# A change to a kernel

A Trainium2 kernel in Tile. Each change is traced through the code before it is run; then its result is given, and at the end why.

## The inputs

From the reference program:

~~~python
D_MODEL = 1024
BATCH = 1
SEQ = 1024
DEPTH = 1
CTX_LEN = 256
GRID_W = 64
RET_HEADS = 4
RET_DK = 128
RET_DV = 128
RET_QK = RET_HEADS * RET_DK
RET_V = RET_HEADS * RET_DV
DIFF_HEADS = 4
DIFF_HD = 64
DIFF_DV = 2 * DIFF_HD
DIFF_QK = DIFF_HEADS * 2 * DIFF_HD
DIFF_V = DIFF_HEADS * DIFF_DV
MIX_WIDTH = RET_V + DIFF_V
IN_COLS = 2 * RET_QK + 2 * RET_V + 2 * DIFF_QK + DIFF_V
D_FF = 2816
CONV_WIDTH = 3
CHUNK = 128
Q_BLOCK = 128
ROPE_BASE = 10000.0
EPS = 1e-6
GN_EPS = 1e-5
N_MOD = 6
kernel_name = "hybrid_retention_diffattn_dit_layer"
_drawn_inputs = setup_inputs
def setup_inputs(seed: int = 0) -> dict:
    key = jax.random.key(seed)
    ks = jax.random.split(key, 20)
    f32 = jnp.float32
    D = D_MODEL
    a = 5.0 + jnp.arange(RET_HEADS, dtype=f32)
    base_logit = jnp.log(2.0 ** a - 1.0)
    return {
        "x": jax.random.normal(ks[0], (BATCH, SEQ, D), f32),
        "c": jax.random.normal(ks[1], (BATCH, D), f32),
        "ctx": jax.random.normal(ks[2], (BATCH, CTX_LEN, D), f32),
        "c_ctx": jax.random.normal(ks[3], (D,), f32),
        "w_mod": jax.random.normal(ks[4], (DEPTH, D, N_MOD * D), f32) * (0.5 * D ** -0.5),
        "b_mod": jax.random.normal(ks[5], (DEPTH, N_MOD * D), f32) * 0.02,
        "norm1_g": 1.0 + 0.02 * jax.random.normal(ks[6], (DEPTH, D), f32),
        "w_in": jax.random.normal(ks[7], (DEPTH, D, IN_COLS), f32) * D ** -0.5,
        "ret_decay_logit": base_logit[None, None, :] + 0.1 * jax.random.normal(ks[8], (DEPTH, 2, RET_HEADS), f32),
        "ret_gn_g": 1.0 + 0.02 * jax.random.normal(ks[9], (DEPTH, 2, RET_V), f32),
        "diff_lambda": 0.1 * jax.random.normal(ks[10], (DEPTH, 4, DIFF_HD), f32),
        "diff_subln_g": 1.0 + 0.02 * jax.random.normal(ks[11], (DEPTH, DIFF_V), f32),
        "w_out": jax.random.normal(ks[12], (DEPTH, MIX_WIDTH, D), f32) * MIX_WIDTH ** -0.5,
        "norm2_g": 1.0 + 0.02 * jax.random.normal(ks[13], (DEPTH, D), f32),
        "w_up": jax.random.normal(ks[14], (DEPTH, D, 2 * D_FF), f32) * D ** -0.5,
        "conv_w": jax.random.normal(ks[15], (DEPTH, CONV_WIDTH, 2 * D_FF), f32) * CONV_WIDTH ** -0.5,
        "conv_b": 0.02 * jax.random.normal(ks[16], (DEPTH, 2 * D_FF), f32),
        "w_down": jax.random.normal(ks[17], (DEPTH, D_FF, D), f32) * D_FF ** -0.5,
        "final_g": 1.0 + 0.02 * jax.random.normal(ks[18], (D,), f32),
    }
def setup_inputs(seed=0):
    import zlib
    import numpy as np
    out = dict(_drawn_inputs(seed))
    spreads = {}
    factors = {'norm1_g': 6.214,
     'ret_gn_g': 8.0,
     'diff_lambda': 5.072,
     'diff_subln_g': 8.0,
     'norm2_g': 8.0,
     'conv_b': 8.0,
     'final_g': 2.903}
    for name, (base, spread) in spreads.items():
        noise = np.random.default_rng([zlib.crc32(name.encode()), seed]).standard_normal(out[name].shape)
        drawn = base * np.exp(spread * noise) if base else spread * noise
        out[name] = __import__('jax').numpy.asarray(drawn.astype(out[name].dtype))
    for name, factor in factors.items():
        out[name] = (out[name] * factor).astype(out[name].dtype)
    return out
~~~

## The kernel

This version passes the check below. Parts that the changes do not touch are left out, as marked.

~~~python
import itertools
from contextlib import ExitStack, nullcontext
import concourse.bass as bass
import concourse.tile as tile
from concourse import mybir
from concourse._compat import with_exitstack
F32 = mybir.dt.float32
F32R = mybir.dt.float32r
BF16 = mybir.dt.bfloat16
AF = mybir.ActivationFunctionType
ALU = mybir.AluOpType
AX = mybir.AxisListType
PSUM = bass.MemoryType.PSUM
DRAM = bass.MemoryType.DRAM
P = 128
D = 1024
KD = D // P
L = 1024
NT = L // P
LC = 256
NTC = LC // P
# ... lines 22 to 32 left out
COL_BMOD = 16
COL_N1 = 64
# ... lines 35 to 38 left out
NCOLS = COL_CB + 44
# ... lines 40 to 75 left out
):
    nc = tc.nc
    mm = nc.tensor.matmul
    kp = ctx.enter_context(tc.tile_pool(name="kp", bufs=1))
    edge = ctx.enter_context(tc.tile_pool(name="edge", bufs=1, side="right"))
    dr = ctx.enter_context(tc.tile_pool(name="dr", bufs=1, space=DRAM))
    cl = kp.tile([P, NCOLS], F32, name="cl")
# ... lines 83 to 104 left out
    def passes(ps, lt, rt, first, last, more=False):
        lh, ll = lt
        rh, rl = rt
        mm(ps, lh, rh, start=first, stop=False, skip_group_check=more)
        mm(ps, lh, rl, start=False, stop=False, skip_group_check=more)
        mm(ps, ll, rh, start=False, stop=last, skip_group_check=more)
# ... lines 111 to 118 left out
    M = NF // 2
    a_d = [[dr.tile([P, 2, 512], F32, name=f"ad{i}_{m}") for m in range(M)] for i in range(3)]
    a_d.append([dr.tile([P, 2, 512], F32, name=f"ad3_{m}") for m in range((M + 1) // 2)])
# ... lines 122 to 126 left out
    with ExitStack() as p1:
        pctx = p1.enter_context(ExitStack())
        first = ExitStack()
        xr = first.enter_context(tc.tile_pool(name="xr", bufs=1, side="right"))
        hp = p1.enter_context(tc.tile_pool(name="hp", bufs=1))
        psx = p1.enter_context(ExitStack())
        pst = psx.enter_context(tc.tile_pool(name="pst1", bufs=3, space=PSUM, side="right"))
        psl = p1.enter_context(ExitStack())
        ps_a = psl.enter_context(tc.tile_pool(name="psa1", bufs=2, space=PSUM))
        psbS = psx.enter_context(ExitStack())
        ps_b = psbS.enter_context(tc.tile_pool(name="psb1", bufs=3, space=PSUM))
        banks = dict(mm=itertools.cycle([ps_b] * 3 + [ps_a] * 2))
        def mm_tile(name):
            return next(banks["mm"]).tile([P, 512], F32, name=name, tag="mm")
        def tr_tile(shape, name):
            return next(banks["tr"]).tile(shape, F32, name=name, tag="tr")
        ev = p1.enter_context(tc.tile_pool(name="ev", bufs=2))
        wp = p1.enter_context(tc.tile_pool(name="wp", bufs=5))
        hT = [[hp.tile([P, KD, 512], F32R, name=f"hT{a}{i}") for i in range(2)] for a in range(2)]
        xs0 = [xr.tile([P, D], F32, name=f"xs{t}") for t in range(4)]
        cT = []
        sm = hp.tile([P, 16], F32, name="sm")
        mcol = hp.tile([P, KD, 2, 2], F32, name="mcol")
        csil = hp.tile([P, KD, 2], F32, name="csil")
        nc.scalar.activation(csil.rearrange("p k t -> p (k t)"), cl[:, COL_C : COL_C + 16], AF.Silu)
        def split_slice(src, pool):
            raw = wr.tile([P, 2, 512], F32, name="raw")
            nc.sync.dma_start(out=raw, in_=src)
            whi = pool.tile([P, 2, 512], F32R, name="whi")
            wlo = pool.tile([P, 2, 512], F32R, name="wlo")
            nc.scalar.copy(whi, raw)
            nc.vector.tensor_tensor(out=wlo, in0=raw, in1=r32(whi), op=ALU.subtract)
            return whi, wlo
        def stream_parts(b):
            sl = []
            def more():
                kk = len(sl)
                sl.append(split_slice(w_in[b][:, 2 * kk : 2 * kk + 2, :], m2p if (b, kk) in ((5, 1), (2, 3)) else wp))
            def get(k, c0, c1):
                return tuple(t[:, k % 2, c0:c1] for t in sl[k // 2])
            return get, more
        def stream_block(b):
            get, more = stream_parts(b)
            for _ in range(KD // 2):
                more()
            return get
        rp = p1.enter_context(tc.tile_pool(name="rp", bufs=1))
        late = p1.enter_context(ExitStack())
        wr = late.enter_context(tc.tile_pool(name="wr", bufs=2))
        def lat_lhs(t, k):
            return tuple(hT[a][t // 4][:, k, (t % 4) * P : (t % 4 + 1) * P] for a in range(2))
        def ctx_lhs(t, k):
            return tuple(cT[a][:, k, t * P : (t + 1) * P] for a in range(2))
# ... lines 180 to 190 left out
        def dv_row(c):
            return dv_d[c * P : (c + 1) * P, :].rearrange("p (h e) -> p h e", h=H)
        class Pair:
            def __init__(self, n):
                self.h, self.g = divmod(n, NT // 2)
                self.qk = rt.tile([P, 2, 2, P], F32, name="qk")
                nc.sync.dma_start(out=self.qk, in_=rqk_d[self.h][:, :, 2 * self.g * P : (2 * self.g + 2) * P].rearrange("p i (s l) -> p i s l", s=2))
            def score(self):
# ... lines 199 to 202 left out
                nc.gpsimd.tensor_tensor(out=self.qq, in0=self.qk[:, 0].unsqueeze(2).to_broadcast(over), in1=qd[:, self.h].unsqueeze(1).to_broadcast(over), op=ALU.mult)
                pc = tr_tile([P, 2, P], "pc2")
                for s in range(2):
                    mm(pc[:, s, :], self.qk[:, 1, s, :], self.qk[:, 0, s, :], start=True, stop=True)
                self.sc = rt.tile(over, F32, name="sc")
                nc.vector.tensor_tensor(out=self.sc, in0=pc.unsqueeze(2).to_broadcast(over), in1=dec[:, self.h].unsqueeze(1).to_broadcast(over), op=ALU.mult)
            def output(self, s):
                if s == 0:
                    self.po = tr_tile([P, 2, 2, P], "po")
                for d in range(2):
                    mm(self.po[:, s, d, :], self.sc[:, s, d, :], self.v[:, s, :], start=True, stop=False)
                    mm(self.po[:, s, d, :], self.qq[:, s, d, :], states_at[self.h][d][:, 2 * self.g + s, :], start=False, stop=True)
            def squares(self):
                self.o = rt.tile([P, 2, 2, P], F32, name="o")
                nc.scalar.copy(self.o, self.po)
# ... lines 218 to 221 left out
                nc.scalar.activation(self.ss, self.ss, AF.Identity, bias=geps)
                nc.gpsimd.tensor_tensor(out=self.ss, in0=self.ss, in1=mhalf[:, :4], op=ALU.pow)
            def gate(self):
                for i in range(4):
                    o = self.o[:, i // 2, i % 2, :]
                    nc.vector.scalar_tensor_tensor(out=o, in0=o, scalar=self.ss[:, i : i + 1], in1=gn[:, i % 2, self.h * P : (self.h + 1) * P], op0=ALU.mult, op1=ALU.mult)
                self.y = rt.tile([P, 2, P], F32, name="y")
                nc.gpsimd.tensor_tensor(out=self.y, in0=self.o[:, :, 0, :], in1=self.o[:, :, 1, :], op=ALU.add)
                last_y[:] = [nc.gpsimd.tensor_tensor(out=self.y, in0=self.y, in1=self.sg, op=ALU.mult)]
            def turn(self):
# ... lines 232 to 235 left out
                nc.scalar.copy(yr[:, 0], pt)
# ... lines 237 to 240 left out
        def states(heads):
# ... lines 242 to 246 left out
            def load_until(n):
                for i in range(len(kvs), min(n, len(seq))):
                    h, d, g, _ = seq[i]
                    kvs.append(kvs[-1] if g == 0 and d == 1 else load_kv(h, g, "kvs", 0))
# ... lines 251 to 256 left out
            yield
            ahead = scaled_keys(0)
            for i, (h, d, g, cs) in enumerate(seq):
                if i % len(one) == 0:
                    states_at[h] = [rt.tile([P, NT, P], F32, name=f"S{e}") for e in range(2)]
# ... lines 262 to 267 left out
                for c in cs:
                    mm(pu[:, c, :], ks[:, c, :], kv[:, 1, c, :], start=True, stop=True)
                for c in cs:
                    made[d] += 1
                    k = made[d] if made[d] >= 0 else NT - 1
                    dst = states_at[h][d][:, NT - 1 - k if d else k, :]
                    if last[d] is None:
                        nc.vector.tensor_copy(dst, pu[:, c, :])
                    else:
                        nc.vector.scalar_tensor_tensor(out=dst, in0=last[d], scalar=cd[:, d * H + h : d * H + h + 1], in1=pu[:, c, :], op0=ALU.mult, op1=ALU.add)
                    last[d] = dst
                yield
        def outputs():
            n_pairs, per_head = H * NT // 2, NT // 2
            pairs, more = {}, states((2, 3))
            for n in range(-2, n_pairs + 2):
# ... lines 284 to 290 left out
                if n == per_head - 1 or forming and n % 2 == 0:
                    next(more)
                yield
                if 0 <= n < n_pairs:
                    pairs[n].output(0)
                yield
                if forming:
                    next(more)
                yield
# ... lines 300 to 302 left out
                yield
                if 0 <= n - 1 < n_pairs:
                    pairs[n - 1].gate()
                if forming:
                    next(more)
                yield
                if 0 <= n - 2 < n_pairs:
                    pairs[n - 2].turn()
                yield
        side = {"g": iter(()), "rate": 0.0, "due": 0.0}
        def tick():
            side["due"] += side["rate"]
            while side["due"] >= 1.0:
                side["due"] -= 1.0
                next(side["g"], None)
        def beside(g, rate, due=0.0):
            for _ in side["g"]:
                pass
            side.update(g=g, rate=rate, due=due)
        def natural(wget, lhs, tiles, finish):
            for t in tiles:
                pt = mm_tile("pn")
                for k in range(KD):
                    passes(pt, lhs(t, k), wget(k, 0, 512), k == 0, k == KD - 1)
                    tick()
                finish(t, pt)
        def store_to(dst, func=AF.Copy, scale=1.0, c0=0, center=False):
            def fin(t, pt):
                st = ev.tile([P, 4, P], F32, name="st")
                nc.scalar.activation(st.rearrange("p h e -> p (h e)"), pt, func, scale=scale)
                if center:
                    mu = ev.tile([P, 32], F32, name="mu")[:, 0:4]
                    nc.vector.tensor_reduce(out=mu, in_=st, axis=AX.X, op=ALU.add)
                    nc.vector.tensor_scalar(out=mu, in0=mu, scalar1=1.0 / P, scalar2=None, op0=ALU.mult)
                    nc.vector.tensor_tensor(out=st, in0=st, in1=mu.unsqueeze(2).to_broadcast([P, 4, P]), op=ALU.subtract)
                nc.sync.dma_start(out=dst(c0 + t), in_=st)
            return fin
        def split_store(src, dst):
            n = src.shape[-1]
            hl = ev.tile([P, 2, 512], F32R, name="xhl")
            nc.scalar.copy(hl[:, 0, :n], src)
            nc.vector.tensor_tensor(out=hl[:, 1, :n], in0=src, in1=r32(hl[:, 0, :n]), op=ALU.subtract)
            nc.sync.dma_start(out=dst.rearrange("p m a l -> (p m) a l"), in_=r32(hl[:, :, :n]))
        def rotated(pt, dst, rtab, blk, scale, col0, h, hf):
# ... lines 347 to 351 left out
            nc.vector.scalar_tensor_tensor(out=xa, in0=pt, scalar=scale, in1=cs, op0=ALU.mult, op1=ALU.mult)
            nc.vector.tensor_tensor(out=xb, in0=xb, in1=sn, op=ALU.mult)
            nc.vector.tensor_tensor(out=xa, in0=xa, in1=xb, op=ALU.add)
            c0 = col0 + hf * 512
            if blk == 32:
                split_store(xa, dst[h][:, :, :, c0 : c0 + 512])
            else:
                nc.sync.dma_start(out=dst[h][:, c0 : c0 + 512], in_=xa)
            return xa
        def natural_copy(xa, h, hf):
            pk = pst.tile([P, 4, P], F32, name="pk", tag="tr")
# ... lines 363 to 365 left out
            nc.scalar.copy(st, pk)
            for i in range(2):
                nc.sync.dma_start(out=kvg_d[1 + 2 * hf + i][:, h, 0], in_=st[:, 2 * i : 2 * i + 2, :])
        def transposed(wget, dst, rtab, blk, scale, col0, order, nat=False):
            todo = None
            for h, hf in order:
                pt = mm_tile("pl")
                for k in range(KD):
                    passes(pt, wget(k, h * P, (h + 1) * P), tuple(hT[a][hf][:, k, :] for a in range(2)), k == 0, k == KD - 1)
                    tick()
                    if todo and k == KD - 2:
                        natural_copy(*todo)
                xa = rotated(pt, dst, rtab, blk, scale, col0, h, hf)
# ... lines 379 to 381 left out
        def modulations2():
            def load(n):
                wt = m2p.tile([P, D], F32, name="wm2", bufs=4)
                tc.keep_in_program_order(nc.sync.dma_start(out=wt, in_=w_mod2[n // KD, n % KD]))
                return wt
            wts, acc, done = [], None, None
            for n in range(4 * KD + 3):
                if n < 4 * KD:
                    wts.append(load(n))
                i, k = divmod(n - 3, KD)
                if k == 0 and n >= 3:
                    done, acc = acc, m2p.tile([P, D], F32, name="macc", bufs=2)
                    nc.gpsimd.memset(acc, 0.0)
                    tc.keep_in_program_order(nc.sync.dma_start(out=acc[0:1, :], in_=rows[:, R_BMOD + (2 + i) * D : R_BMOD + (3 + i) * D]))
                if n >= 3:
                    nc.vector.scalar_tensor_tensor(out=acc, in0=wts.pop(0), scalar=csil[:, k, 0:1], in1=acc, op0=ALU.mult, op1=ALU.add)
                if k == 3 and i > 0:
                    turned_sums(i - 1, done)
                yield
            yield
            yield
            turned_sums(3, acc)
        def turned_sums(i, acc):
            if i in (0, 3):
                dst = g1_d if i == 0 else g2_d
                for n in range(2):
                    pg = pst.tile([P, 512], F32, name="pg", tag="tr")
                    mm(pg, ones, acc[:, n * 512 : (n + 1) * 512], start=True, stop=True)
                    st = ev.tile([P, 512], F32, name="st")
                    nc.scalar.copy(st, pg)
                    nc.sync.dma_start(out=dst[:, n * 512 : (n + 1) * 512], in_=st)
            else:
                pg = pst.tile([P, KD, 2], F32, name="pg2", tag="tr")
                for d in range(KD):
                    mm(pg[:, d, :], acc[:, d * P : (d + 1) * P], ones[:, 0:2], start=True, stop=True)
                if i == 1:
                    nc.vector.tensor_copy(m2[:, 0, :], pg[:, :, 0])
                else:
                    nc.vector.tensor_scalar(out=m2[:, 1, :], in0=pg[:, :, 0], scalar1=1.0, scalar2=None, op0=ALU.add)
                    nc.vector.tensor_tensor(out=m2[:, 1, :], in0=m2[:, 1, :], in1=cl[:, COL_N2 : COL_N2 + KD], op=ALU.mult)
        by_head = [(h, hf) for h in range(H) for hf in range(2)]
        m2c = p1.enter_context(ExitStack())
        with ExitStack() as p0:
            xp = p0.enter_context(tc.tile_pool(name="xp", bufs=1))
            cz = xp.tile([P, KD, 32], F32, name="cz")
            nc.gpsimd.memset(cz, 0.0)
            nc.vector.tensor_copy(cz[:, :, 0:2], csil)
            fold = xp.tile([P, 2], F32, name="fold")
            nc.vector.tensor_tensor(out=fold, in0=ident[:, 0:2], in1=ident[:, 32:34], op=ALU.add)
            for g in (64, 96):
# ... lines 432 to 460 stand in the diff
                rsqrt(sm[:, col : col + 1], sm[:, col : col + 1], 1.0 / D, EPS, 1)
                nc.vector.tensor_scalar(out=xt, in0=xt, scalar1=sm[:, col : col + 1], scalar2=None, op0=ALU.mult)
            def modulate(tiles, d, who, hi, lo):
                n = len(tiles) * P
                pt = pst.tile([P, 512], F32, name="pt", tag="tr")
                for i, t in enumerate(tiles):
                    nc.tensor.transpose(pt[:, i * P : (i + 1) * P], t[:, d * P : (d + 1) * P], ident)
                sh = mcol[:, d, 0, who : who + 1]
                a = mcol[:, d, 1, who : who + 1]
                nc.scalar.activation(hi, pt[:, :n], AF.Identity, scale=a, bias=sh)
                tmp = xp.tile([P, 512], F32, name="tmp", bufs=2)
# ... lines 472 to 545 stand in the diff
        lg = rc.tile([P, 8], F32, name="lg")
        dec = rc.tile([P, H, 2, P], F32, name="dec")
        qd = rc.tile([P, H, 2, P], F32, name="qd")
        kd = rc.tile([P, H, 2], F32, name="kd")
        cd = rc.tile([P, 8], F32, name="cd")
        geps = rc.tile([P, 1], F32, name="geps")
        nc.vector.memset(geps, GN_EPS * P)
# ... lines 553 to 559 stand in the diff
        for h in range(H):
            pt = mm_tile("pc")
            for k in range(KD):
                passes(pt[:, :LC], wg(k, h * P, (h + 1) * P), tuple(cT[a][:, k, :] for a in range(2)), k == 0, k == KD - 1)
            split_store(pt[:, :LC], dk_d[h][:, :, :, 0:LC])
        transposed(wg, dk_d, rtab, 32, 1.0, LC, by_head[1:])
        with tc.tile_pool(name="rc0", bufs=1) as r0:
            lp = r0.tile([P, 4, 64], F32, name="lp")
            nc.sync.dma_start(out=lp.rearrange("p a b -> p (a b)"), in_=rows[0, R_LAM : R_LAM + 256].partition_broadcast(P))
            nc.sync.dma_start(out=lg, in_=rows[0, R_DEC : R_DEC + 8].partition_broadcast(P))
            mk = r0.tile([P, 2, P], F32, name="mk")
            for dst, c0, n in ((dec, K_REL, H * 2 * P), (qd, K_Q, H * 2 * P), (mk, K_M, 2 * P)):
                nc.sync.dma_start(out=dst, in_=consts[:, c0 : c0 + n].rearrange("p (h d l) -> p h d l", d=2, l=P) if dst is not mk else consts[:, c0 : c0 + n].rearrange("p (d l) -> p d l", d=2))
            nc.sync.dma_start(out=kd, in_=consts[:, K_K : K_K + 2 * H].rearrange("p (h d) -> p h d", d=2))
            nc.sync.dma_start(out=gn, in_=rows[0, R_GN : R_GN + 1024].rearrange("(d e) -> d e", d=2).partition_broadcast(P))
            lpm = r0.tile([P, 2, 64], F32, name="lpm")
            nc.vector.tensor_tensor(out=lpm, in0=lp[:, 0:4:2, :], in1=lp[:, 1:4:2, :], op=ALU.mult)
            ls = r0.tile([P, 2], F32, name="ls")
            nc.vector.tensor_reduce(out=ls, in_=lpm, axis=AX.X, op=ALU.add)
            nc.scalar.activation(ls, ls, AF.Exp)
            nc.vector.tensor_scalar(out=nlam, in0=ls[:, 1:2], scalar1=ls[:, 0:1], scalar2=LAMBDA_INIT, op0=ALU.subtract, op1=ALU.subtract)
            nc.vector.tensor_scalar(out=subg, in0=cl[:, COL_SUB : COL_SUB + H], scalar1=(1.0 - LAMBDA_INIT) * SQP, scalar2=None, op0=ALU.mult)
            ez = r0.tile([P, 8], F32, name="ez")
            zz = r0.tile([P, 8], F32, name="zz")
            z2 = r0.tile([P, 8], F32, name="z2")
            acc = r0.tile([P, 8], F32, name="acc")
            nc.vector.tensor_scalar(out=ez, in0=lg, scalar1=-1.0, scalar2=None, op0=ALU.mult)
            nc.vector.tensor_tensor(out=ez, in0=ez, in1=lg, op=ALU.min)
            nc.scalar.activation(ez, ez, AF.Exp)
            nc.vector.tensor_scalar(out=zz, in0=ez, scalar1=2.0, scalar2=None, op0=ALU.add)
            nc.vector.reciprocal(zz, zz)
            nc.vector.tensor_tensor(out=zz, in0=zz, in1=ez, op=ALU.mult)
            nc.vector.tensor_tensor(out=z2, in0=zz, in1=zz, op=ALU.mult)
            nc.vector.memset(acc, 1.0 / 19.0)
            for m in range(17, 0, -2):
                nc.vector.tensor_tensor(out=acc, in0=acc, in1=z2, op=ALU.mult)
                nc.vector.tensor_scalar(out=acc, in0=acc, scalar1=1.0 / m, scalar2=None, op0=ALU.add)
            nc.vector.tensor_tensor(out=acc, in0=acc, in1=zz, op=ALU.mult)
            nc.vector.tensor_scalar(out=lg, in0=lg, scalar1=0.0, scalar2=None, op0=ALU.min)
            nc.vector.scalar_tensor_tensor(out=lg, in0=acc, scalar=-2.0, in1=lg, op0=ALU.mult, op1=ALU.add)
            nc.vector.tensor_scalar(out=gn, in0=gn, scalar1=SQP, scalar2=None, op0=ALU.mult)
            nc.scalar.activation(cd, lg, AF.Exp, scale=float(P))
            for h in range(H):
                for d in range(2):
                    l1 = lg[:, d * H + h : d * H + h + 1]
                    nc.scalar.activation(dec[:, h, d, :], dec[:, h, d, :], AF.Exp, scale=l1)
                    nc.vector.tensor_tensor(out=dec[:, h, d, :], in0=dec[:, h, d, :], in1=mk[:, d, :], op=ALU.mult)
# ... lines 607 to 609 left out
        natural(wg, ctx_lhs, range(NTC), store_to(kvg_row(1), center=True))
        natural(wg, lat_lhs, range(NT), store_to(kvg_row(1), c0=NTC, center=True))
        wg = stream_block(1)
        natural(wg, ctx_lhs, range(NTC), store_to(kvg_row(0), scale=RET_SCALE))
        beside(iter(()), 0.0)
        pctx.close()
        m2c.close()
        rtab = load_rope(0)
        rtx = p1.enter_context(ExitStack())
        rt = rtx.enter_context(tc.tile_pool(name="rt", bufs=2, side="right"))
        transposed(wg, [q[:, 1] for q in rqk_d], rtab, 64, RET_SCALE, 0, by_head, True)
        wg = stream_block(3)
        psbS.close()
# ... lines 623 to 625 left out
        banks.update(mm=itertools.cycle([ps_a, ps_a, mm2]), tr=itertools.cycle([pst] * 3 + [tr2] * 2))
        beside(states((0, 1)), 21 / 62, 0.7)
        natural(wg, lat_lhs, range(NT), store_to(kvg_row(2), func=AF.Silu, c0=NTC))
        wg = stream_block(0)
        beside(outputs(), 1.35, -18.0)
# ... lines 631 to 634 left out
        beside(iter(()), 0.0)
        rtx.close()
        late.close()
        psx.close()
        banks["mm"] = itertools.repeat(ps_a)
        alv, alp, alk, al, alpad, alq = [aload.enter_context(tc.tile_pool(name=f"al{nm}", bufs=2, side="right", reuse_waits="tile")) for nm in ("v", "p", "k", "", "pad", "q")]
        pss = {m: aload.enter_context(tc.tile_pool(name=f"pss{m}", bufs=1, space=PSUM, side="right", reuse_waits="tile")) for m in (1, 0)}
        alpad.tile([P, 1024], F32, name="alpad", bufs=1)
        n_units = NT * H
        units = {}
        class Unit:
            def __init__(self, i):
                self.h, self.qt = divmod(i, NT)
# ... lines 648 to 651 left out
            def scores(self, m):
                self.pa[m] = pss[m].tile([P, 1536], F32, name="pA")
                qs = slice(self.qt % 4 * P, (self.qt % 4 + 1) * P)
                for c0, c1 in ((0, 512), (512, 1024), (1024, LK)):
                    for i in range(2):
                        mm(self.pa[m][:, c0:c1], self.q[:, m, i, qs], self.k[:, m, c0:c1], start=(i == 0), stop=(i == 1))
            def least(self, m):
                nc.vector.tensor_reduce(out=self.mt[:, m : m + 1], in_=self.pa[m][:, :LK], axis=AX.X, op=ALU.min)
            def exp(self, m):
                self.p[m] = alp.tile([P, LK], F32, name=f"p{m}")
                nc.scalar.activation(self.p[m], self.pa[m][:, :LK], AF.Exp, scale=-1.0, bias=self.mt[:, m : m + 1], accum_out=self.s[:, m : m + 1])
            def ratio(self):
                self.r = al.tile([P, 32], F32, name="r")[:, 0:1]
                nc.vector.reciprocal(self.r, self.s[:, 1:2])
                nc.vector.scalar_tensor_tensor(out=self.r, in0=self.r, scalar=self.s[:, 0:1], in1=nlam, op0=ALU.mult, op1=ALU.mult)
            def combine(self):
                nc.vector.scalar_tensor_tensor(out=self.p[0], in0=self.p[1], scalar=self.r, in1=self.p[0], op0=ALU.mult, op1=ALU.add)
# ... lines 669 to 672 left out
            def turned(self, g):
                if self.aT is None:
                    self.aT = at.tile([P, NKT, P], F32, name="aT")
                n = min(4, NKT - 4 * g)
                nc.scalar.copy(self.aT[:, 4 * g : 4 * g + n, :], self.pt[g][:, :n, :])
            def values(self, g):
                if g == 0:
                    self.pv = psa.tile([P, P], F32, name="pv", tag="s", bufs=2)
                for c in range(4 * g, min(4 * g + 4, NKT)):
                    mm(self.pv, self.aT[:, c, :], self.v[:, c, :], start=(c == 0), stop=(c == NKT - 1))
            def out(self):
                self.o = at.tile([P, P], F32, name="oa")
                nc.scalar.copy(self.o, self.pv)
            def square(self):
# ... lines 687 to 690 left out
                nc.gpsimd.tensor_tensor(out=self.e, in0=self.s[:, 0:1], in1=self.s[:, 0:1], op=ALU.mult)
            def rstd(self):
                nc.vector.scalar_tensor_tensor(out=self.ss, in0=self.e, scalar=EPS * P, in1=self.ss, op0=ALU.mult, op1=ALU.add)
# ... lines 694 to 702 left out
            def low(self):
                nc.vector.scalar_tensor_tensor(out=self.lo, in0=self.py, scalar=self.gain, in1=r32(self.hi), op0=ALU.mult, op1=ALU.subtract)
# ... lines 705 to 708 left out
        def load(i):
            h, qt = divmod(i, NT)
# ... lines 711 to 729 left out
        for i in range(3):
            with tc.issue_after(last_y[0].ins):
                fore.append(load(i))
# ... lines 733 to 738 left out
        psl.close()
# ... lines 740 to 743 left out
    yT = [[p.tile([P, KD, 512], F32R, name=f"yT{a}{i}") for i, p in enumerate((ypa, ypb))] for a in range(2)]
    ctx_wo = ctx.enter_context(ExitStack())
    wo = ctx_wo.enter_context(tc.tile_pool(name="wo", bufs=1))
    g1 = wo.tile([P, D], F32, name="g1")
    def out_weights(n, sl, eng=nc.sync, low=nc.vector, lag=0):
        raws = []
        for k in range(KD + lag):
            if k < KD:
                raw = wo.tile([P, 512], F32, name="woraw", bufs=4)
                eng.dma_start(out=raw, in_=w_out[n][:, k, :])
                raws.append(raw)
            yield
            if k >= lag:
                whi = wo.tile([P, 512], F32R, name="wohi", bufs=9)
                wlo = wo.tile([P, 512], F32R, name="wolo", bufs=9)
                nc.scalar.copy(whi, raws[k - lag])
                low.tensor_tensor(out=wlo, in0=raws[k - lag], in1=r32(whi), op=ALU.subtract)
                sl.append((whi, wlo))
    wo_first = []
    wo_gen = out_weights(0, wo_first, nc.gpsimd, nc.gpsimd, 2)
    with ExitStack() as p2:
        at = p2.enter_context(tc.tile_pool(name="at", bufs=2))
# ... lines 766 to 768 left out
        for n in range(n_units + 8):
# ... lines 770 to 775 left out
            if n in (8, 10, 12, 14):
                a, i = divmod(n // 2 - 4, 2)
# ... lines 778 to 785 left out
            if n + 3 < n_units:
                after = units[n - 5].pool_ins if n >= 5 else last_va[0]
                with tc.issue_after(after.ins):
                    fore.append(load(n + 3))
        in_order(start)
    aload.close()
    ctx_r = ctx.enter_context(ExitStack())
    wst = ctx_r.enter_context(tc.tile_pool(name="wst", bufs=2, side="right"))
    wop = ctx_r.enter_context(tc.tile_pool(name="wop", bufs=6, side="right"))
    psA = ctx_r.enter_context(tc.tile_pool(name="psA", bufs=4, space=PSUM))
    def split_op(src):
        hi = wop.tile([P, 4, P], F32R, name="whi")
        lo = wop.tile([P, 4, P], F32R, name="wlo")
        nc.scalar.copy(hi, src)
        nc.vector.tensor_tensor(out=lo, in0=src, in1=r32(hi), op=ALU.subtract)
        return hi, lo
    def raw_load(name, src, pool=None):
        o = (pool or wst).tile([P, KD, P], F32, name=name)
        nc.sync.dma_start(out=o, in_=src)
        return o
    def product(ps, op, tt, first):
        hi, lo = op
        for k in range(4):
            passes(ps, (hi[:, k, :], lo[:, k, :]), (tt[0][:, k, :], tt[1][:, k, :]), first and k == 0, k == 3, not first)
# ... lines 810 to 812 left out
    x1hp = rawp.enter_context(tc.tile_pool(name="x1h", bufs=1, side="right"))
    rwp = rawp.enter_context(tc.tile_pool(name="rwp", bufs=1, side="right"))
    pstS = ExitStack()
    pst = pstS.enter_context(tc.tile_pool(name="pst3", bufs=2, space=PSUM, side="right"))
    x1lS = ExitStack()
    x1lp = x1lS.enter_context(tc.tile_pool(name="x1l", bufs=1, side="right"))
    xo = x1lS.enter_context(tc.tile_pool(name="xo", bufs=1, side="right"))
    x1 = [(x1lp if t < 4 else x1hp).tile([P, D], F32, name=f"x1_{t}") for t in range(NT)]
    raw0 = rwp.tile([P, KD, 512], F32, name="raw0")
    sm2 = rwp.tile([P, 64], F32, name="sm2")
    for t in range(NT):
        nc.sync.dma_start(out=x1[t], in_=x[t * P : (t + 1) * P, :])
    def norm2(t):
        nc.sync.dma_start(out=x1_d[t], in_=x1[t])
        sq = xo.tile([P, D], BF16, name="sq2")
        nc.scalar.activation(sq, x1[t], AF.Square, accum_out=sm2[:, t : t + 1])
        rsqrt(sm2[:, t : t + 1], sm2[:, t : t + 1], 1.0 / D, EPS, 1)
        nc.vector.tensor_scalar(out=x1[t], in0=x1[t], scalar1=sm2[:, t : t + 1], scalar2=None, op0=ALU.mult)
    def turned(hf, d, raw, on_act):
        pt = pst.tile([P, 512], F32, name="pt3", tag="tr")
# ... lines 833 to 861 left out
    with ExitStack() as p3:
        ps = p3.enter_context(tc.tile_pool(name="ps3", bufs=2, space=PSUM))
        for n in range(2):
# ... lines 865 to 867 left out
            for t in range(NT):
# ... lines 869 to 872 left out
                dst = x1[t][:, n * 512 : (n + 1) * 512]
# ... lines 874 to 920 left out
        return (next(bank_cycle) if pool is None else pool).tile([P, 512], F32, name=name, tag="bank")
# ... lines 922 to 939 left out
    chain, second, first, fifth, third = {}, {}, {}, {}, {}
# ... lines 941 to 959 left out
    beside(iter(()), 0.0)
    tmpS.close()
    rawp.close()
    bank_cycle = itertools.cycle([psC] * 2 + [psB] * 2 + [psA] * 4)
    with ExitStack() as p4:
        up = p4.enter_context(tc.tile_pool(name="up", bufs=2, side="right", reuse_waits="tile"))
        def conv(u, idx):
            w = [cl[:, COL_CW + i * 44 + idx : COL_CW + i * 44 + idx + 1] for i in range(3)]
            t = up.tile([P, L], F32, name="tconv", bufs=4)
            nc.scalar.activation(t, u, AF.Identity, scale=w[1], bias=cl[:, COL_CB + idx : COL_CB + idx + 1])
            nc.vector.scalar_tensor_tensor(out=t[:, 1:], in0=u[:, : L - 1], scalar=w[0], in1=t[:, 1:], op0=ALU.mult, op1=ALU.add)
            nc.vector.scalar_tensor_tensor(out=t[:, : L - 1], in0=u[:, 1:], scalar=w[2], in1=t[:, : L - 1], op0=ALU.mult, op1=ALU.add)
            return t
        third_b = p4.enter_context(tc.tile_pool(name="third_b", bufs=1, side="right", reuse_waits="tile"))
        raws.append(up_load(NSUM))
        held = {}
        def down_operands(j, g):
            m, odd = divmod(j, 2)
# ... lines 978 to 987 left out
            nc.vector.tensor_tensor(out=s21[:, 1, :], in0=held["hi"], in1=hi, op=ALU.add)
# ... lines 989 to 992 left out
        class Block:
# ... lines 994 to 998 left out
            def begin(self):
# ... lines 1000 to 1006 left out
                self.ua = first[j] if j in first else first_sum(self.chain, second[j])
                self.ub = up.tile([P, L], F32, name="ub")
            def middle(self):
                j = self.j
                product(self.chain, self.op("p6"), T2, False)
                nc.scalar.copy(self.ua[:, 512:], self.chain)
                if j < NSUM:
                    self.third, self.fifth = third[j], fifth[j]
                    nc.vector.tensor_tensor(out=self.ua[:, 512:], in0=self.fifth, in1=self.ua[:, 512:], op=ALU.add)
# ... lines 1016 to 1019 left out
                nc.scalar.copy(self.ub[:, 512:], self.chain)
                nc.vector.tensor_tensor(out=self.ub[:, 512:], in0=self.fifth, in1=self.ub[:, 512:], op=ALU.add)
            def end(self):
# ... lines 1023 to 1025 left out
                nc.vector.tensor_tensor(out=self.ua[:, 512:], in0=self.third, in1=self.ua[:, 512:], op=ALU.add)
                nc.scalar.copy(self.ub[:, :512], self.chain)
            def gated(self):
# ... lines 1029 to 1031 left out
                nc.vector.tensor_tensor(out=ta, in0=ta, in1=tb, op=ALU.mult)
                down_operands(self.j, ta)
        last = None
        for j in range(NF):
            if NSUM < j + 1 < NF:
                raws.append(up_load(j + 1))
            blk = Block(j)
            blk.begin()
            if last is not None:
# ... lines 1041 to 1045 left out
        C = 512
# ... lines 1047 to 1051 left out
        def step(pd, a, b, first, last, more=False, ts=range(4)):
            for t in ts:
                passes(pd[t], tuple(g[:, t * P : (t + 1) * P] for g in a), b, first, last, more)
        c1 = [bank(f"c1_{t}", psB if t < 2 else psC) for t in range(4)]
        c2 = [bank(f"c2_{t}", psA) for t in range(4)]
        for m in range(2):
            pa = flat(raw_load("wra", a_d[0][m].rearrange("p c (a b) -> p (c a) b", b=P)))
            pb = wst.tile([P, KD, P], F32, name="wrb")
# ... lines 1060 to 1065 left out
    ctx_t.close()
    ctx_y.close()
    ctx_ya.close()
    with ExitStack() as p5:
        dop = p5.enter_context(tc.tile_pool(name="dop", bufs=2, side="right", reuse_waits="tile"))
        fin = p5.enter_context(tc.tile_pool(name="fin", bufs=1, side="right", reuse_waits="tile"))
        wres = p5.enter_context(tc.tile_pool(name="wres", bufs=1, reuse_waits="tile"))
        slots = itertools.cycle(("wra", "wrb"))
        def a_pair(i, m, n=2, alone=False):
            raw = raw_load(next(slots), a_d[i][m].rearrange("p c (a b) -> p (c a) b", b=P)) if n == 2 else wst.tile([P, KD, P], F32, name=next(slots))
            if n == 1:
                nc.sync.dma_start(out=raw[:, 0:4, :], in_=a_d[i][m][:, 0, :].rearrange("p (a b) -> p a b", b=P))
            raw = flat(raw)[:, : n * C]
            if alone:
                return [split1(raw[:, c * C : (c + 1) * C]) for c in range(n)]
            o = dop.tile([P, 2, 2 * C], F32R, name="ghl")
            nc.scalar.copy(o[:, 0, : n * C], raw)
            nc.vector.tensor_tensor(out=o[:, 1, : n * C], in0=raw, in1=r32(o[:, 0, : n * C]), op=ALU.subtract)
# ... lines 1084 to 1104 left out
        acc = [fin.tile([P, D], F32, name=f"acc{t}") for t in range(NT)]
        g2bc = fin.tile([P, D], F32, name="g2bc")
        nc.sync.dma_start(out=g2bc, in_=g2_d)
        fg = fin.tile([P, D], F32, name="fg")
        nc.sync.dma_start(out=fg, in_=rows[0, R_FG : R_FG + D].partition_broadcast(P))
        sm4 = fin.tile([P, NT, 2], F32, name="sm4")
        halves = [slice(0, C), slice(C, D)]
        def keep(pd, r, c):
            for t in range(4):
                nc.scalar.copy(acc[4 * r + t][:, halves[c]], pd[t])
        def add_to(pd, r, c):
            for t in range(4):
                dst = acc[4 * r + t][:, halves[c]]
                nc.vector.tensor_tensor(out=dst, in0=pd[t], in1=dst, op=ALU.add)
        def residual(t, c, src=None):
            xt = fin.tile([P, C], F32, name="x1t", bufs=4)
            nc.sync.dma_start(out=xt, in_=x1_d[t][:, halves[c]])
            dst = acc[t][:, halves[c]]
            nc.vector.tensor_tensor(out=dst, in0=dst if src is None else src, in1=g2bc[:, halves[c]], op=ALU.mult)
            nc.vector.tensor_tensor(out=dst, in0=dst, in1=xt, op=ALU.add)
            jk = fin.tile([P, C], BF16, name="jk", bufs=2)
            nc.scalar.activation(jk, dst, AF.Square, accum_out=sm4[:, t, c : c + 1])
        def rstd(t):
            nc.vector.tensor_tensor(out=sm4[:, t, 0:1], in0=sm4[:, t, 0:1], in1=sm4[:, t, 1:2], op=ALU.add)
            rsqrt(sm4[:, t, 0:1], sm4[:, t, 0:1], 1.0 / D, EPS, 1)
        def scaled(t, c0, c1_):
            x_ = acc[t][:, c0:c1_]
            nc.vector.scalar_tensor_tensor(out=x_, in0=x_, scalar=sm4[:, t, 0:1], in1=fg[:, c0:c1_], op0=ALU.mult, op1=ALU.mult)
# ... lines 1133 to 1150 left out
        for m in range(M):
# ... lines 1152 to 1156 left out
            nc.scalar.copy(hi, W[m, 1, 0])
            less(lo, W[m, 1, 0], r32(hi))
            T4s.append((hi, lo))
        add_to(c1, 1, 1)
        add_to(c2, 0, 1)
        def rows_before(m):
            if m < 4:
                residual(m, 1)
                rstd(m)
                scaled(m, 0, D)
                residual(4 + m, 1)
                dst = acc[4 + m][:, C:]
                nc.vector.tensor_tensor(out=dst, in0=dst, in1=fg[:, C:], op=ALU.mult)
# ... lines 1170 to 1199 left out
    for kind, hd in ((0, 128), (1, 64)):
        nf = hd // 4
        inv = np.power(f(10000.0), -np.arange(nf, dtype=f) / f(nf)).astype(f)
        ang = np.concatenate([row[:, None] * inv, col[:, None] * inv], axis=-1)
        cs, sn = np.cos(ang).astype(f).T, np.sin(ang).astype(f).T
        cs, sn = (np.repeat(t, P // hd, axis=0) for t in (cs, sn))
        rope[:, kind, 0] = np.concatenate([cs, cs], axis=0)
        rope[:, kind, 1] = np.concatenate([-sn, sn], axis=0)
    return k, rope.transpose(0, 1, 2, 3)
def lay_out(inputs):
    import numpy as np
    a = {k: np.asarray(v) for k, v in inputs.items()}
    def col(v):
        return v.reshape(-1, P).T
    c2 = np.stack([col(a["c"].reshape(-1)), col(a["c_ctx"].reshape(-1))], axis=-1).reshape(P, 16)
    cols = np.concatenate(
        [c2, col(a["b_mod"][0]), col(a["norm1_g"][0]), col(a["norm2_g"][0]), col(a["diff_subln_g"][0]),
         col(a["conv_w"][0].reshape(-1)), col(a["conv_b"][0])], axis=1)
    rows = np.concatenate(
        [a["b_mod"][0], a["ret_gn_g"][0].reshape(-1), a["final_g"].reshape(-1),
         a["ret_decay_logit"][0].reshape(-1), a["diff_lambda"][0].reshape(-1)])[None, :]
    consts, rope = shape_constants()
    def kmajor(w, nb):
        k, n = w.shape
        return w.reshape(k // P, P, nb, n // nb).transpose(2, 1, 0, 3)
    w_in = kmajor(a["w_in"][0], 7)
    pairs = w_in[4:6].reshape(2, P, KD, H, 2, 64).swapaxes(4, 5)
    w_in = np.concatenate([w_in[:4], pairs.reshape(2, P, KD, 512), w_in[6:]])
    arrays = {
        "x": a["x"][0],
        "ctxt": a["ctx"][0],
        "cols": cols,
# ... lines 1232 to 1238 stand in the diff
        "w_up": kmajor(a["w_up"][0], 2 * NF),
        "w_down": a["w_down"][0].reshape(NF, P, D),
    }
    return {k: np.ascontiguousarray(v) for k, v in arrays.items()}
def kernel(**inputs):
    import concourse.bacc as bacc
    from concourse.bass_utils import run_bass_kernel_spmd
    arrays = lay_out(inputs)
    nc = bacc.Bacc("TRN2", target_bir_lowering=False, num_devices=1)
    args = [nc.dram_tensor(n, v.shape, mybir.dt.from_np(v.dtype), kind="ExternalInput").ap() for n, v in arrays.items()]
    out = nc.dram_tensor("out_0_dram", (L, D), F32, kind="ExternalOutput").ap()
    with tile.TileContext(nc) as tc:
        kernel_body(tc, *args, out)
    r = run_bass_kernel_spmd(nc, [arrays], core_ids=[0])
    return r.results[0]["out_0_dram"].reshape(1, L, D)
~~~

## The check

Each version is built for the chip and then run in the instruction-level simulator with its race detector on. The run must end, and the outputs must be finite and agree with the reference within bounds. A version can fail by a data race, a semaphore race, a deadlock, NaN or inf, wrong values, a read of memory that it has not written, or a refusal by the build. The simulator fills memory that was never written with NaN and refuses most reads of bytes that still belong to an earlier tile. Tile gives a tile its slot at its first write; tiles of one tag take their slots in the order in which the code first writes them, while other ready work may be reordered; a deadlock over slots is found when the kernel is built. The race detector takes semaphore waits and drains, with what follows from them, as order. Queue order serves between TensorE's matmuls and transposes, except in the row-tile case below; on another engine it does not order a compute instruction's write after an earlier compute instruction's read, whatever the distance. It also counts as data races, when nothing orders them, two engines on one PSUM bank and 32-partition quadrant, reads included; two matmuls from different row tiles of one tiling mode into one bank and quadrant; and two Pool instructions in which different Q7 cores both read or both write the same 16 partitions, the cores being counted from each operand's start partition. A wait on an engine's compute instruction covers its earlier compute instructions. Most reads of SBUF or PSUM bytes last written under another tensor's name are refused, padding included.

## Change 1, to the kernel above

~~~diff
--- before.py
+++ after.py
@@ -432,29 +432,22 @@
                 nc.vector.tensor_tensor(out=fold, in0=fold, in1=ident[:, g : g + 2], op=ALU.add)
             bsc = xp.tile([P, KD], F32, name="bsc", bufs=7)
             nc.vector.tensor_scalar(out=bsc, in0=cl[:, COL_BMOD + 8 : COL_BMOD + 16], scalar1=1.0, scalar2=None, op0=ALU.add)
-            def mod_part(i, q, between=None):
-                if q == 0:
-                    mods[i] = mm_tile("pr")
-                raw = []
-                for kk in (2 * q, 2 * q + 1):
-                    raw.append(xp.tile([P, 2, 512], F32, name="wt", tag="xt", bufs=5))
-                    nc.sync.dma_start(out=raw[-1], in_=w_mod[i][:, 2 * kk : 2 * kk + 2, :])
-                    if between is not None and kk % 2 == 0:
-                        between()
+            def mod_load(d, q):
+                wt = xp.tile([P, 4, 2 * P], F32, name="wt", bufs=5)
+                nc.sync.dma_start(out=wt, in_=w_mod[d][:, 4 * q : 4 * q + 4, :])
+                wts[d, q] = wt
+            def mod_part(d, q):
+                wt = wts.pop((d, q))
                 for g in range(4):
-                    mm(mods[i][32 * g : 32 * g + 32, :], cz[:, 4 * q + g, :], raw[g // 2][:, g % 2, :], start=(q == 0), stop=(q == 1))
-            def mod_columns(i):
-                d0, s = 4 * (i // 2), 1 - i % 2
-                rw = xp.tile([P, 512], F32, name="rw", bufs=2)
-                nc.scalar.copy(rw, mods[i])
-                pm = pst.tile([P, 4, 2], F32, name="pm", tag="tr")
-                for j in range(4):
+                    mm(mods[32 * g : 32 * g + 32, d % 2], cz[:, 4 * q + g, :], wt[:, g, :], start=(q == 0), stop=(q == 1))
+            def mod_columns(d):
+                rw = xp.tile([P, 2 * P], F32, name="rw", bufs=2)
+                nc.scalar.copy(rw, mods[:, d % 2])
+                pm = pst.tile([P, 2, 2], F32, name="pm", tag="tr")
+                for j in range(2):
                     mm(pm[:, j, :], rw[:, j * P : (j + 1) * P], fold, start=True, stop=True)
-                dst = mcol[:, d0 : d0 + 4, s, :]
-                bias = bsc[:, d0 : d0 + 4] if s else cl[:, COL_BMOD + d0 : COL_BMOD + d0 + 4]
-                nc.vector.tensor_tensor(out=dst, in0=pm, in1=bias.unsqueeze(2).to_broadcast([P, 4, 2]), op=ALU.add)
-                if s:
-                    nc.vector.tensor_tensor(out=dst, in0=dst, in1=cl[:, COL_N1 + d0 : COL_N1 + d0 + 4].unsqueeze(2).to_broadcast([P, 4, 2]), op=ALU.mult)
+                nc.vector.tensor_scalar(out=mcol[:, d, 1, :], in0=pm[:, 1, :], scalar1=bsc[:, d : d + 1], scalar2=cl[:, COL_N1 + d : COL_N1 + d + 1], op0=ALU.add, op1=ALU.mult)
+                nc.vector.tensor_scalar(out=mcol[:, d, 0, :], in0=pm[:, 0, :], scalar1=cl[:, COL_BMOD + d : COL_BMOD + d + 1], scalar2=None, op0=ALU.add)
             def normalize(xt, col):
                 sq = xp.tile([P, D], BF16, name="sq", bufs=1)
                 nc.scalar.activation(sq, xt, AF.Square, accum_out=sm[:, col : col + 1])
@@ -472,74 +465,87 @@
                 nc.vector.tensor_scalar(out=tmp[:, :n], in0=pt[:, :n], scalar1=a, scalar2=sh, op0=ALU.mult, op1=ALU.add)
                 eng = nc.gpsimd if d % 2 else nc.vector
                 eng.tensor_tensor(out=lo, in0=tmp[:, :n], in1=r32(hi), op=ALU.subtract)
-            mods = {}
+            mods, wts = mm_tile("pr").rearrange("p (a b) -> p a b", a=2), {}
             wget, more = stream_parts(6)
+            xc = []
+            xs1 = [xp.tile([P, D], F32, name=f"xs1_{t}") for t in range(4)]
             def load_row(t):
-                nc.sync.dma_start(out=xs0[t], in_=x[t * P : (t + 1) * P, :])
-            def first_latents(half):
-                for d in range(4 * half, 4 * half + 4):
-                    modulate(xs0, d, 0, hT[0][0][:, d, :], hT[1][0][:, d, :])
+                nc.sync.dma_start(out=xs0[t] if t < 4 else xs1[t - 4], in_=x[t * P : (t + 1) * P, :])
+            def latents(half, d):
+                modulate((xs0, xs1)[half], d, 0, hT[0][half][:, d, :], hT[1][half][:, d, :])
             def part_products(t, k):
                 passes(part[t], lat_lhs(t, k), wget(k, 0, 512), k == 0, k == KD - 1)
                 tick()
-            def other_rows():
-                xc, xs = [], []
-                for t in range(NTC):
-                    xc.append(xp.tile([P, D], F32, name=f"xc{t}"))
-                    nc.sync.dma_start(out=xc[t], in_=ctxt[t * P : (t + 1) * P, :])
-                for t in range(4, 8):
-                    xs.append(xp.tile([P, D], F32, name="xt", tag="xt", bufs=5))
-                    nc.sync.dma_start(out=xs[-1], in_=x[t * P : (t + 1) * P, :])
+            def second_rows():
+                for t in range(4):
+                    normalize(xs1[t], 6 + t)
+                    yield
+                for d in range(KD):
+                    latents(1, d)
+                    yield
+            def ctx_rows():
                 for t in range(NTC):
                     normalize(xc[t], t)
-                    yield
-                for t in range(4, 8):
-                    normalize(xs[t - 4], 2 + t)
                     yield
                 for d in range(KD):
                     modulate(xc, d, 1, cT[0][:, d, :], cT[1][:, d, :])
                     yield
-                for d in range(KD):
-                    modulate(xs, d, 0, hT[0][1][:, d, :], hT[1][1][:, d, :])
-                    yield
             store = store_to(dv_row, c0=NTC)
-            for i in range(2):
-                for q in range(2):
-                    t = 2 * i + q
-                    mod_part(i, q, lambda: load_row(t))
-                    normalize(xs0[t], 2 + t)
-                    if i:
-                        more()
-                mod_columns(i)
-            mod_part(2, 0)
-            first_latents(0)
+            mod_load(0, 0)
+            for t in range(3):
+                load_row(t)
+            mod_load(0, 1)
+            load_row(3)
+            more()
+            for n in range(2, 5):
+                mod_load(*divmod(n, 2))
+            for q in range(2):
+                mod_part(0, q)
+            mod_load(2, 1)
+            for t in range(4):
+                normalize(xs0[t], 2 + t)
+            mod_columns(0)
+            latents(0, 0)
+            for q in range(2):
+                mod_part(1, q)
+            mod_columns(1)
+            latents(0, 1)
+            more()
             part = [mm_tile("pn") for _ in range(4)]
-            for k in range(4):
-                for t in range(4):
-                    part_products(t, k)
-                if k == 0:
-                    mod_part(2, 1)
-                    mod_columns(2)
-                if k == 1:
-                    mod_part(3, 0)
-                if k == 2:
-                    mod_part(3, 1)
-                    mod_columns(3)
-            more()
-            more()
-            first_latents(1)
-            first.close()
-            cp = pctx.enter_context(tc.tile_pool(name="cp", bufs=1, side="right"))
-            cT.extend(cp.tile([P, KD, LC], F32R, name=f"cT{a}") for a in range(2))
-            beside(other_rows(), 0.9, 0.0)
-            for ts in ((0, 1), (2,), (3,)):
-                for k in range(4, KD):
-                    for t in ts:
-                        part_products(t, k)
-                for t in ts:
-                    store(t, part[t])
-            side["rate"] = 0.6
-            natural(wget, ctx_lhs, range(NTC), store_to(dv_row))
+            for k in range(KD):
+                n = k + 2
+                if k == 5:
+                    beside(second_rows(), 0.9)
+                if k == 6:
+                    first.close()
+                    cp = pctx.enter_context(tc.tile_pool(name="cp", bufs=1, side="right"))
+                    cT.extend(cp.tile([P, KD, LC], F32R, name=f"cT{a}") for a in range(2))
+                    for t in range(NTC):
+                        xc.append(xp.tile([P, D], F32, name="xc", tag="wt", bufs=5))
+                        nc.sync.dma_start(out=xc[t], in_=ctxt[t * P : (t + 1) * P, :])
+                if n + 1 < KD:
+                    for q in range(2):
+                        mod_load(n + 1, q)
+                if k in (1, 2):
+                    load_row(2 * k + 2)
+                    load_row(2 * k + 3)
+                if k in (1, 3):
+                    more()
+                part_products(0, k)
+                if n < KD:
+                    mod_part(n, 0)
+                part_products(1, k)
+                if n < KD:
+                    mod_part(n, 1)
+                part_products(2, k)
+                if n < KD:
+                    mod_columns(n)
+                    latents(0, n)
+                part_products(3, k)
+            for t in range(4):
+                store(t, part[t])
+            beside(ctx_rows(), 0.7)
+            natural(wget, lat_lhs, range(4, 6), store)
             beside(iter(()), 0.0)
         rc = late.enter_context(tc.tile_pool(name="rc", bufs=1))
         gn = rc.tile([P, 2, 512], F32, name="gn")
@@ -553,7 +559,8 @@
         m2p = m2c.enter_context(tc.tile_pool(name="m2p", bufs=1))
         pad(m2p, 128)
         rtab = load_rope(1)
-        natural(wget, lat_lhs, range(4, NT), store)
+        natural(wget, lat_lhs, range(6, NT), store)
+        natural(wget, ctx_lhs, range(NTC), store_to(dv_row))
         wg = stream_block(5)
         beside(modulations2(), 37 / 156)
         transposed(wg, dk_d, rtab, 32, 1.0, LC, by_head[:1])
@@ -1232,7 +1239,7 @@
         "rows": rows,
         "consts": consts,
         "rope": rope,
-        "w_mod": kmajor(a["w_mod"][0][:, : 2 * D], 4)[[2, 0, 3, 1]],
+        "w_mod": kmajor(a["w_mod"][0][:, : 2 * D].reshape(D, 2, KD, P).transpose(0, 2, 1, 3).reshape(D, 2 * D), KD),
         "w_mod2": a["w_mod"][0][:, 2 * D :].reshape(KD, P, 4, D).transpose(2, 0, 1, 3),
         "w_in": w_in,
         "w_out": kmajor(a["w_out"][0], 2),
~~~

### Trace

1. Hunks in order.
 - Hunk 1 replaces four `mods[i]` PSUM tiles by one `mods` viewed as [P, 2, 256]. `wt` becomes [P, 4, 256] with its own tag and bufs=5. `rw` becomes [P, 256], `pm` [P, 2, 2], and `mcol` is written per d.
 - Hunk 2 reorders loads and products. It adds `xs1` (four [P, D] tiles), places `xc` in tag "wt", moves `first.close()` to k == 6, and splits `other_rows` into `second_rows` and `ctx_rows`.
 - Hunk 3 leaves latent tiles 6, 7 and the context product for after `p0`.
 - Hunk 4 changes the host layout of `w_mod`.

2. Does the host layout match? Columns `[: 2 * D]` are shift then scale. The `reshape(D, 2, KD, P).transpose(0, 2, 1, 3)` gives column order (d, s, p), and `kmajor(..., KD)` gives [8, 128, 8, 256]. So `w_mod[d][:, 4 * q : 4 * q + 4, :]` is [P, 4, 256], equal to `wt`. Within a block, columns 0..127 are shift and 128..255 scale. The old order `[2, 0, 3, 1]` with `s = 1 - i % 2` had the same meaning: blocks 2 and 3 are scale. The arithmetic follows: `mcol[:, d, 1, :]` = (pm[1] + bsc) * norm1 with bsc = bias + 1, and `mcol[:, d, 0, :]` = pm[0] + bias. The formula is preserved.

3. Are the new operands legal? `tensor_scalar` takes one PSUM tensor `pm[:, 1, :]` and two [P, 1] fp32 pointer scalars of one dtype, and writes fp32 SBUF. The matmul has K=128, M=32, N=256, into partitions 32g: column tiles of one row tile. The page on the vector engine allows two pointer scalars if their dtypes agree, which they do.

4. Do written-bits break with two halves in one bank? `mods` is 512 fp32, a whole bank. The PSUM page of the Trainium skill says a first matmul clears the bits of the bank for the quadrants it writes. For d=0: q=0 starts in quadrants 0..3, then q=1 adds, then `mod_columns(0)` reads half 0. Only then does d=1, q=0 clear the bits again, leaving the data. In the loop, `mod_part(n, 0)` and `mod_part(n, 1)` are separated only by `part_products(1, k)`, which writes another bank. No start falls inside another open group of that bank. n=7 goes to half 1 likewise. All 128 partitions of the half are written before `nc.scalar.copy(rw, mods[:, d % 2])`.

5. Can ScalarE read half 0 while TensorE writes half 1? Both touch one bank, so an unordered pair would collide. They are slices of one tile, and Tile serializes same-bank accesses by two engines within a tensor. `mod_part(d + 1, 0)` therefore waits for the copy of d. There is no conflict, only lost overlap.

6. PSUM slots. The cycle is b, b, b, a, a. `mods` takes b; `part` takes b, b, a, a: all five are live through the loop. `pm` and `pt` use `pst`, 3 banks, so 8 in all. The next `mm_tile`, for latent tile 4, is in ps_b and needs the slot of `mods`, last read at `mod_columns(7)` (k=5). Tile 5 needs part[0], read by `store(0, part[0])`, already written in the code. No cycle results. The later phase of the cycle shifts (11 tiles instead of 14), but those users take tiles one at a time.

7. "wt" slots, 5. Loads (0,0), (0,1), then `divmod(n, 2)` for 2..4 gives (1,0), (1,1), (2,0). The sixth, (2,1), comes after `mod_part(0, *)`. At k=0 loads (3,0), (3,1) take the slots of (0,1), (1,0), both consumed above. At k=2, n=4, live tiles are (4,0), (4,1), (5,0), (5,1). At k=4 d=7 is loaded; at k=5 `n + 1 < KD` fails. At k=6 two `xc` tiles follow d=7, after all `mod_part` calls. Each `wts.pop` finds its key. `xc` is 4 KiB, the slot's size, and its DMA fills it.

8. Weight slices. `more()` runs once, once again before `part`, and at k=1 and k=3. k=0..3 use sl[0], sl[1]; k=4,5 use sl[2]; k=6,7 use sl[3], made at k=3. Four of five wp slots are held until the context product; `stream_block(5)` comes after it and puts kk=1 in m2p, so it waits on earlier readers only.

9. Is `hT` ready? d=0 and 1 are made before the loop; `latents(0, n)` with n = k + 2 precedes use at k = n. d=7 is made at k=5, so `first.close()` at k=6 follows the last use of `xs0`; `cT` then takes the freed 16 KiB through Tile's dependencies.

10. Side work. `second_rows` starts at k=5 with rate 0.9: three steps at k=5 (normalizations only), 7 by the end of k=6, 10 by k=7. Its first `latents(1, 0)` runs at k=6, after `mcol` for d=7. Rows 4..7 are loaded at k=1 and k=2 (`load_row(2 * k + 2)` gives 4, 5, then 6, 7). The rest is drained by `beside(ctx_rows(), 0.7)`, before `natural(..., range(4, 6), store)` reads `hT[a][1]`. `ctx_rows` is drained inside `p0`, so `cT` is complete before the moved context product, and `cp` stays open until `pctx.close()`. `sm` columns 0..9 stay distinct.

11. Destinations. `store` writes dv rows 2..9 for t = 0..7; `store_to(dv_row)` writes 0 and 1. Each is written once.

12. Space. `xp` now holds cz 1024, fold 32, bsc 224, wt 20480, xs1 16384, rw 2048, sq 2048, tmp 4096: 46336 bytes. It grew by about 6 KiB, and the lower pools are partly unprinted. A comparison is possible: after `p0`, the same stack base carries rc (at least 12416: gn, dec, qd and small ones), m2p (whi and wlo 8192, wm2 16384, macc 8192) and rc0 (about 2752), together at least 47936 bytes, with the 16 KiB `cp` on the right where `xr` of 16 KiB stood. The unchanged later phase is larger, so `xp` fits where that did.

13. Could the queues lock? DVE's `mcol` write for d waits on `pm`, which waits on `rw`, which waits on `mod_part(d, 1)`, which waits on its load; each stands earlier in the code. Slot waits also point backwards.

14. Forecast: no fault is found. The riskiest access is the ScalarE read of one half of `mods` beside TensorE writes of the other. It is closed by `nc.scalar.copy(rw, mods[:, d % 2])` being on the same tile, in code order between the two groups. The remaining doubt is unprinted lines and space.

Verdict before the run: it passes the check (chance of passing: 87 in 100).

### Result

The version passed the check. It also gave the right result on a Trainium2 chip.

## Why change 1 passed

A near version deadlocked:

~~~text
DeadlockException: Deadlock detected!
Tile pr_403 (needed by I-404, InstMatmult from kernel.py::444) is waiting for a slot of tag 'mm' of pool 'psa1' (bufs=2); all of that tag's slots are held by pn_301, pn_302.
Tile wt_486 (needed by I-487, InstDMACopy from kernel.py::437) is waiting for a slot of tag 'wt' (without tag= or offset=, a tile's tag is its name) of pool 'xp' (bufs=5); all of that tag's slots are held by wt_345, wt_347, wt_394, wt_396, wt_484.
Tile rtab0_2045 (needed by I-2047, InstDMACopy from kernel.py::183) is waiting for a slot of tag 'rtab0' (without tag= or offset=, a tile's tag is its name) of pool 'rp' (bufs=1); all of that tag's slots are held by rtab0_839.
[cut]
~~~

From that version to this one:

~~~diff
--- before.py
+++ after.py
@@ -438,12 +438,10 @@
                 wts[d, q] = wt
             def mod_part(d, q):
-                if q == 0:
-                    mods[d] = mm_tile("pr")
                 wt = wts.pop((d, q))
                 for g in range(4):
-                    mm(mods[d][32 * g : 32 * g + 32, : 2 * P], cz[:, 4 * q + g, :], wt[:, g, :], start=(q == 0), stop=(q == 1))
+                    mm(mods[32 * g : 32 * g + 32, d % 2], cz[:, 4 * q + g, :], wt[:, g, :], start=(q == 0), stop=(q == 1))
             def mod_columns(d):
                 rw = xp.tile([P, 2 * P], F32, name="rw", bufs=2)
-                nc.scalar.copy(rw, mods[d][:, : 2 * P])
+                nc.scalar.copy(rw, mods[:, d % 2])
                 pm = pst.tile([P, 2, 2], F32, name="pm", tag="tr")
                 for j in range(2):
@@ -468,5 +466,5 @@
                 eng = nc.gpsimd if d % 2 else nc.vector
                 eng.tensor_tensor(out=lo, in0=tmp[:, :n], in1=r32(hi), op=ALU.subtract)
-            mods, wts = {}, {}
+            mods, wts = mm_tile("pr").rearrange("p (a b) -> p a b", a=2), {}
             wget, more = stream_parts(6)
             xc = []
~~~

The easiest place to break is the bank budget of the first product. The cycle is `[ps_b] * 3 + [ps_a] * 2`, and the four `part` tiles stay live until `store(t, part[t])` after the loop.

The near version calls `mods[d] = mm_tile("pr")` for every d. Its draws run b, b for d = 0 and 1; b, a, a, b for `part`; b, b for d = 2 and 3; then d = 4 falls on `psa1`. Both slots there hold `part[1]` and `part[2]`, matching the message: `pr_403` waits on tag 'mm' of 'psa1', held by `pn_301`, `pn_302`. Those accumulations need `hT` at d = 4, which needs `mod_columns(4)`, which needs that tile: a cycle. The waits of `wt_486` and `rtab0_2045` are likely consequences.

This version draws once: `mods, wts = mm_tile("pr").rearrange("p (a b) -> p a b", a=2), {}`. One tile takes b, `part` takes b, b, a, a, and nothing draws again until `natural(wget, lat_lhs, range(4, 6), store)`, whose draw comes after the stores. Reusing the halves by `d % 2` is sound because each half's group is closed before the next start clears the bank's bits (the PSUM page), and Tile orders the copy of one half against the writes of the other.

The trace in hindsight. Step 6 decided it: one `mods` tile plus four `part` tiles, "all five are live through the loop", exactly the five `mm` slots with no draw inside. Steps 4 and 5 close the sharing of the bank. Recounts of the wt slots, the side steps (3, 7, 10), the xp sum 46336 and the 6 KiB growth hold.

Step 12 is false in one figure: "rc0 (about 2752)". The printed tiles give 1024 + 1024 + 512 + 32 + 4 × 32 = 2720, so "at least 47936" should be 47904, still above 46336. The partly unprinted lower pools lie under both phases, and the printed tiles give a lower bound for the later one, so the comparison holds; the build confirms the space. Step 14's riskiest access was the half-bank read, whereas the near run shows the slot draw was closest to failure.

To carry over. When a change allocates a rotating PSUM tile inside a loop while accumulators from the same cycle stay open across that loop, write out the draw sequence per pool and check that no draw lands on a pool whose slots wait for that loop's own results.
